# A change to a kernel

A Trainium2 kernel in raw Bass. Each change is traced through the code before it is run; then its result is given, and at the end why.

## The inputs

From the reference program:

~~~python
D_MODEL = 2048
BATCH = 1
SEQ = 512
DEPTH = 1
GRID_W = 64
ROPE_THETA = 10000.0
Q_BLOCK = 128
EPS = 1e-6
HEAD_DIM = 128
HA = 8
HKV = 2
G_A = HA // HKV
HB = 8
QK_NOPE = 128
QK_ROPE = 64
V_DIM = 128
KV_RANK = 512
QK_B = QK_NOPE + QK_ROPE
W_QA = HA * HEAD_DIM
W_KA = HKV * HEAD_DIM
W_VA = HKV * HEAD_DIM
W_QB = HB * QK_B
W_CKV = KV_RANK
W_KPE = QK_ROPE
W_IN = W_QA + W_KA + W_VA + W_QB + W_CKV + W_KPE
MIX_A = HA * HEAD_DIM
MIX_B = HB * V_DIM
MIX_W = MIX_A + MIX_B
D_FF = 4 * D_MODEL
N_MOD = 6
kernel_name = "hybrid_gqa_mla_axialrope_block"
_drawn_inputs = setup_inputs
def setup_inputs(seed: int = 0) -> dict:
    key = jax.random.key(seed)
    ks = jax.random.split(key, 20)
    f = jnp.float32
    def w(k, shape, fan_in):
        return jax.random.normal(k, shape, f) * (fan_in ** -0.5)
    def gain(k, shape):
        return 1.0 + 0.05 * jax.random.normal(k, shape, f)
    L = DEPTH
    return {
        "x": jax.random.normal(ks[0], (BATCH, SEQ, D_MODEL), f),
        "c": jax.random.normal(ks[1], (BATCH, D_MODEL), f),
        "w_ada": w(ks[2], (L, D_MODEL, N_MOD * D_MODEL), D_MODEL),
        "b_ada": 0.02 * jax.random.normal(ks[3], (L, N_MOD * D_MODEL), f),
        "g_pre_attn": gain(ks[4], (L, D_MODEL)),
        "w_in": w(ks[5], (L, D_MODEL, W_IN), D_MODEL),
        "g_q_a": gain(ks[6], (L, HEAD_DIM)),
        "g_k_a": gain(ks[7], (L, HEAD_DIM)),
        "g_ckv": gain(ks[8], (L, KV_RANK)),
        "w_kv_b": w(ks[9], (L, KV_RANK, HB * (QK_NOPE + V_DIM)), KV_RANK),
        "g_out_a": gain(ks[10], (L, MIX_A)),
        "g_out_b": gain(ks[11], (L, MIX_B)),
        "w_out": w(ks[12], (L, MIX_W, D_MODEL), MIX_W),
        "g_post_attn": gain(ks[13], (L, D_MODEL)),
        "g_pre_mlp": gain(ks[14], (L, D_MODEL)),
        "w_mlp_in": w(ks[15], (L, D_MODEL, D_FF), D_MODEL),
        "w_mlp_out": w(ks[16], (L, D_FF, D_MODEL), D_FF),
        "g_post_mlp": gain(ks[17], (L, D_MODEL)),
    }
def setup_inputs(seed=0):
    import zlib
    import numpy as np
    out = dict(_drawn_inputs(seed))
    spreads = {}
    factors = {'g_pre_attn': 7.518,
     'g_q_a': 8.0,
     'g_k_a': 8.0,
     'g_ckv': 3.505,
     'g_out_a': 3.224,
     'g_out_b': 3.352}
    for name, (base, spread) in spreads.items():
        noise = np.random.default_rng([zlib.crc32(name.encode()), seed]).standard_normal(out[name].shape)
        drawn = base * np.exp(spread * noise) if base else spread * noise
        out[name] = __import__('jax').numpy.asarray(drawn.astype(out[name].dtype))
    for name, factor in factors.items():
        out[name] = (out[name] * factor).astype(out[name].dtype)
    return out
~~~

## The kernel

This version passes the check below. Parts that the changes do not touch are left out, as marked.

~~~python
import math
from contextlib import ExitStack
import numpy as np
import concourse.bass as bass
from concourse import mybir
F32, F32R = mybir.dt.float32, mybir.dt.float32r
ACT, ALU, AX = mybir.ActivationFunctionType, mybir.AluOpType, mybir.AxisListType
P = 128
T = 512
NT = T // P
D = 2048
KD = D // P
COLS = 512
NB = D // COLS
QROWS = 2
RING = 4
HEADS = 8
RANK = 512
KR = RANK // P
ROPE_B = 64
D_FF = 4 * D
GROUPS = 8
FCH = D_FF // GROUPS // P
EPS = 1e-6
SCALE_A = 1.0 / math.sqrt(128)
SCALE_B = 1.0 / math.sqrt(128 + ROPE_B)
# ... lines 27 to 35 stand in the diff
def w_after(c):
    return {1: 0, 3: 1, 5: 2, 6: 3} if c < NB else {1: 0, 3: 1, 5: 2}
# ... lines 38 to 45 left out
    after = [u for u, w in w_after(c).items() if w == i][0]
# ... lines 47 to 49 left out
PROJ_RAW = phase_raw(MODS) + 3
PROJ_W = start_n(MODS, 0)
PROJ_BLOCKS = 4
def has_third(b, j):
    return b in (1, PROJ_BLOCKS) or j < 4
def proj_raw(b, j):
    return PROJ_RAW + sum(2 + has_third(c, i) for c in range(1, b + 1) for i in range(UNITS_D) if c < b or i < j)
KV_RAW = proj_raw(PROJ_BLOCKS + 1, 0)
KV_W = PROJ_W + PROJ_BLOCKS * UNITS_D
# ... lines 59 to 84 left out
class At:
    depth = RING
    def __init__(self, const, i=None, per=0):
        assert per % RING == 0
        self.const, self.i, self.per = const, i, per
    def slot(self):
        return self.const % RING
    def count(self, times=1, more=0, each=1):
# ... lines 93 to 103 stand in the diff
    def step(self, instruction):
        instruction.then_inc(self.sem, 1)
        self.n += 1
        self.engine.wait_ge(self.sem, self.loop + self.n)
    def enter(self, i, per):
        self.loop, self.at, self.per = i * per, self.n, per
# ... lines 110 to 112 left out
def build(nc, a, out, x1_dram, y_dram):
    with ExitStack() as ctx:
        sem = lambda name: ctx.enter_context(nc.semaphore(name))
        base, KB = 16512, 1024
        room = ctx.enter_context(nc.sbuf_tensor("room", [P, 53000], F32))
        def sb(name, kb, shape, dtype=F32):
            size = int(np.prod(shape)) * 4
            assert int(kb * KB) + size <= 53000 * 4, name
            return nc.alloc_sbuf_tensor_at(name, [P] + list(shape), dtype, offset=base + int(kb * KB))
# ... lines 122 to 127 left out
        ident = small("ident", [P])
        rot = small("rot", [P])
        ones = small("ones", [P])
# ... lines 131 to 138 left out
        mod_m = small("mod_m", [2 * KD])
# ... lines 140 to 151 left out
        hi = [sb(f"hi{i}", 20 + 4 * i, [QROWS, COLS], F32R) for i in range(RING)]
        lo = [sb(f"lo{i}", 36 + 4 * i, [QROWS, COLS], F32R) for i in range(RING)]
        x_tok = [sb(f"x_tok{t}", at, [D]) for t, at in enumerate((148, 156, 180, 116))]
# ... lines 155 to 161 stand in the diff
        for name, at in (("q", 100), ("qr", 178)):
            stage[name] = (sb(f"{name}_hi", at, [2, T], F32R), sb(f"{name}_lo", at + 4, [2, T], F32R))
        o_hi, o_lo = sb("o_hi", 52, [KD, T], F32R), sb("o_lo", 84, [KD, T], F32R)
        h2_hi, h2_lo = sb("h2_hi", 52, [KD, T], F32R), sb("h2_lo", 84, [KD, T], F32R)
        x_t = sb("x_t", 116, [KD, T])
        x_at = lambda k: x_t[:, KD - 1 - k, :]
# ... lines 168 to 176 stand in the diff
        x_res = sb("x_res", 148, [NT, D])
        start_acc = [sb(f"start_acc{i}", at, [COLS]) for i, at in enumerate((188, 190, 192, 202, 148, 150, 152, 154))]
        sum_at = lambda s, q: start_acc[(4 if s >= 2 else 0) + 2 * (s % 2) + q]
        q_park = sb("q_park", 156, [4, T])
        mod_acc = [sb(f"mod_acc{i}", at, [HALF]) for i, at in enumerate((180, 152, 180, 180))]
# ... lines 182 to 186 left out
        tok = sb("tok", 194, [NT, COLS])
# ... lines 188 to 190 left out
        c_hi, c_lo = sb("c_hi", 186, [KR, T], F32R), sb("c_lo", 148, [KR, T], F32R)
# ... lines 192 to 214 left out
        psum = ctx.enter_context(nc.psum_tensor("bank", [P, 8, COLS], F32))
        bank = [psum[:, i, :] for i in range(8)]
        sets = (bank[0:4], bank[4:8])
# ... lines 218 to 228 left out
        x_d = a["x"].rearrange("b (t p) d -> (b t) p d", p=P)
# ... lines 230 to 235 left out
        raw_used, hi_ready, w_used = sems("raw_used hi_ready w_used")
        dve_own, pool_own = sems("dve_own pool_own")
        x_landed = [sem(f"x_landed{i}") for i in range(NT)]
        vec_landed, const_landed, tab_landed, ones_ready = sems("vec_landed const_landed tab_landed ones_ready")
        vec_turned, vec_ready, exp_c = sems("vec_turned vec_ready exp_c")
        half_summed, heads_out, bias_added = sems("half_summed heads_out bias_added")
        x_sq, x_var, x_sqrt, x_normed, x_turned, x_t_ready = sems("x_sq x_var x_sqrt x_normed x_turned x_t_ready")
        mod_summed, mod_reduced, mod_read = sems("mod_summed mod_reduced mod_read")
        cols_ready, h_hi_ready, h_ready = sems("cols_ready h_hi_ready h_ready")
        copied, c_sq, var_ready, sqrt_ready, rstd_ready = sems("copied c_sq var_ready sqrt_ready rstd_ready")
        tok_ready, turned, turned_out = sems("tok_ready turned turned_out")
        kr_copied, kr_turned, kr_sum, kr_hi_done, kr_ready = sems("kr_copied kr_turned kr_sum kr_hi_done kr_ready")
        c_hi_done, c_ready, kg_hi_done, kg_ready = sems("c_hi_done c_ready kg_hi_done kg_ready")
        q_hi_done, k_hi_done, qk_ready, v_hi_done, v_ready = sems("q_hi_done k_hi_done qk_ready v_hi_done v_ready")
        s_done, nb_ready, exp_done, rt_ready, p_act_ready, p_dve_ready = sems("s_done nb_ready exp_done rt_ready p_act_ready p_dve_ready")
# ... lines 251 to 272 left out
        TURNS = [4, 4, 4, 2, 4]
# ... lines 274 to 279 stand in the diff
        def at_out(n, j):
            r = 3 * j if j < 4 else 2 * j + 4
            if isinstance(n, int):
                return At(OUT_RAW + OUT_RAW_N * n + r), At(OUT_W + OUT_W_N * n + j)
            return At(OUT_RAW + r, n, OUT_RAW_N), At(OUT_W + j, n, OUT_W_N)
# ... lines 285 to 293 left out
        def gate_units(g, j):
# ... lines 295 to 299 left out
            ks = [g * 2 + i // 2] + ([2 * (GROUPS - 1) + i // 2] if first else [])
# ... lines 301 to 323 left out
        def _(sp):
# ... lines 325 to 342 left out
            def start_weights(c, i):
# ... lines 344 to 351 left out
                sp.wait_ge(raw_used, at.count(1, 1 - at.depth))
                for to, width, cols in parts:
                    dst = raw[at.slot()][:].rearrange("p q n -> p (q n)")[:, to:to + 4 * width].rearrange("p (q n) -> p q n", q=4)
# ... lines 355 to 360 stand in the diff
            for i in range(3):
# ... lines 362 to 368 stand in the diff
                            sp.dma_start(raw[at.slot()][:, q, :].rearrange("p (h e) -> p h e", h=HEADS),
                                         q_b[j, :, q, :, P:P + ROPE_B]).then_inc(raw_landed[at.slot()], 16)
# ... lines 371 to 488 left out
            for t in range(NT):
                for half in range(2):
                    sp.wait_ge(out_ready, 4 * t + 2 * half + 2)
                    cols = slice(half * D // 2, (half + 1) * D // 2)
                    sp.dma_start(out_d[t][:, cols], x1_back[t][:, cols]).then_inc(out_saved, 16)
            sp.wait_ge(out_saved, 16 * 2 * NT)
        landings = [0] * START_RING
        landed_at = {}
        twice = [start_w(c, i) for c in range(NB) for i in range(3)] + [start_w(c, 2) for c in range(NB, MODS)]
# ... lines 498 to 504 stand in the diff
            if at.const < OUT_RAW:
                assert at.i is None
                value = landed_at[at.const]
            else:
                slot = at.slot()
# ... lines 510 to 512 left out
            engine.wait_ge(raw_landed[at.slot()], value)
        @block.scalar
        def _(act):
            def split_hi(r, w, pairs=None):
                wait_raw(act, r)
                if w.i is not None or w.const >= RING:
                    act.wait_ge(w_used, w.count(1, 1 - RING))
                for dst, src in (pairs or [(hi[w.slot()][:], raw[r.slot()][:])]):
# ... lines 521 to 529 stand in the diff
                act.wait_ge(x_var, t + 1)
                nc.scalar.activation(stat_s[:, t, 0:1], stat_v[:, t, 0:1], ACT.Sqrt).then_inc(x_sqrt, 1)
            for t in range(NT):
                act.wait_ge(x_landed[t], 16)
# ... lines 534 to 543 left out
            def start_w_hi(c, i):
                at, w = StartAt(start_w(c, i)), At(start_n(c, i))
                flat = lambda x: x[:].rearrange("p q n -> p (q n)")
                dst, src = flat(hi[w.slot()]), flat(raw[at.slot()])
                if c < NB:
                    n = HALF if i < 3 else COLS
                    split_hi(at, w, [(dst[:, 0:n], src[:, 0:n])])
                elif i < 2:
                    split_hi(at, w)
                else:
                    dup = dst[:, 0:COLS].rearrange("p (k m e) -> p k m e", k=4, m=2)
                    one = src[:, 0:4 * ROPE_B].rearrange("p (k e) -> p k e", k=4)
                    split_hi(at, w, [(dup[:, :, m, :], one) for m in range(2)] + [(dst[:, COLS:HALF], src[:, 4 * ROPE_B:4 * ROPE_B + COLS])])
            def start_h(c):
                act.wait_ge(cols_ready, c + 1)
                if c >= NB:
                    act.wait_ge(w_used, start_n(c - NB, 3) + 1)
                for j in range(4):
# ... lines 562 to 567 stand in the diff
                            ins = nc.scalar.activation(dst, x_at(k), ACT.Copy, scale=g)
                        else:
                            ins = nc.scalar.activation(dst, x_at(k), ACT.Identity, scale=g, bias=b)
                    ins.then_inc(h_hi_ready, 1)
# ... lines 572 to 580 stand in the diff
            for c in range(1, NB):
# ... lines 582 to 594 left out
            for c in range(NB + 1, MODS):
                start_w_hi(c, 0)
                start_h(c)
# ... lines 598 to 604 stand in the diff
                    act.dma_start(rot[:], a["rot"]).then_inc(tab_landed, 16)
                    act.dma_start(tab_t[:], a["tab_t"]).then_inc(tab_landed, 16)
                    act.dma_start(tab_a[:], a["tab_a"]).then_inc(tab_landed, 16)
# ... lines 608 to 619 stand in the diff
                elif b <= 4:
                    for t in range(NT):
                        nc.scalar.activation(tok[:, t, :], s[t][:], ACT.Copy).then_inc(copied, 1)
                elif b <= 6:
                    for n in range(4):
                        nc.scalar.activation(k_nope[:, 4 * (b - 5) + n, :], s[n][:], ACT.Copy).then_inc(copied, 1)
                else:
                    for t in range(NT):
                        dst = v_lat[:, t, 4 * (b - 7):4 * (b - 7) + 4, :].rearrange("p h e -> p (h e)")
                        nc.scalar.activation(dst, s[t][:], ACT.Copy).then_inc(copied, 1)
            def turned_copy(b):
                for n in range(TURNS[b]):
                    act.wait_ge(turned, TURNS_SUM[b] + n + 1)
                    src = sets[b % 2][n][:]
                    if b == 0:
                        k = 3 * KD + 2 * HEADS + n
                        nc.scalar.activation(ckv[:, n, :], src, ACT.Copy, scale=gains[:, k:k + 1]).then_inc(turned_out, 1)
                    elif b == 3:
                        nc.scalar.activation(k_gqa[:, n, :], src, ACT.Copy).then_inc(turned_out, 1)
                    else:
# ... lines 640 to 646 stand in the diff
                    split_hi(*proj_at(b, j))
                    if b == 1 and j == 0:
                        act.wait_ge(w_used, PROJ_W)
                        nc.scalar.activation(tmp[0][:], bank[4][:], ACT.Copy).then_inc(kr_copied, 1)
                        nc.scalar.activation(q_o[:, HEADS + QH, :], bank[5][:], ACT.Copy, scale=SCALE_B).then_inc(heads_out, 1)
# ... lines 652 to 663 left out
                    if j == 5 and b == 1:
                        act.wait_ge(rstd_ready, 1)
                        for t in range(NT):
                            nc.scalar.activation(tok[:, t, :], sets[0][t][:], ACT.Copy, scale=rstd[:, t, 0:1]).then_inc(copied, 1)
                    if j == 7 and b == 1:
# ... lines 669 to 678 stand in the diff
                    act.wait_ge(s_done, H * 4 - 4)
                if grp:
                    act.wait_ge(bias_added, QH)
                nc.scalar.activation(flat(stage["q"][0][:, bass.ds(h & 1, 1), :]), flat(q_o[:, bass.ds(h + grp * HEADS, 1), :]), ACT.Copy).then_inc(q_hi_done, 1)
            def stage_k(h, pair=None):
                if pair is not None:
                    nc.scalar.activation(flat(stage["qr"][0][:, bass.ds(pair & 1, 1), :]), flat(q_rot[:, bass.ds(pair, 1), :]), ACT.Copy)
                nc.scalar.activation(flat(stage["k"][0][:, bass.ds(h & 1, 1), :]), flat(k_nope[:, bass.ds(h, 1), :]), ACT.Copy).then_inc(k_hi_done, 1)
            def values_hi(dst, g):
# ... lines 688 to 693 stand in the diff
                    b = 4 + (j - 3) // 2
                    act.wait_ge(w_used, KV_W if b == 4 else KV_W + 2 * (b - 4))
                    if b == 4:
                        act.wait_ge(turned, TURNS_SUM[4])
                    copy_out(b)
                if j == 6:
                    act.wait_ge(mod_read, MODS + 2)
# ... lines 701 to 703 left out
                if j == 4:
                    nc.scalar.activation(kg_hi[:], k_gqa[:], ACT.Copy).then_inc(kg_hi_done, 1)
# ... lines 706 to 710 left out
            values_hi(vg1, 1)
# ... lines 712 to 722 stand in the diff
            def stage_values(h):
                nc.scalar.activation(stage["v"][0][:].rearrange("p (c e) -> p c e", c=NT), v_lat[:, :, bass.ds(h, 1), :].rearrange("p t a e -> p t (a e)"),
                                     ACT.Copy).then_inc(v_hi_done, 1)
            def exp(t, H):
                act.wait_ge(nb_ready, H * 4 + (t + 1))
                nc.scalar.activation(prob[:, t, :], bank[t][:], ACT.Exp, bias=top[:, t:t + 1], accum_out=total[:, t:t + 1]).then_inc(exp_done, 1)
# ... lines 729 to 739 left out
            def attend(cur, nxt, after, pair=None):
# ... lines 741 to 759 left out
                if nxt:
                    exp(1, nxt[2])
                    normalise(0, nxt[2])
                    exp(2, nxt[2])
                    normalise(1, nxt[2])
# ... lines 765 to 777 stand in the diff
            attend(A(HEADS - 2), A(HEADS - 1), B(0), 0)
            attend(A(HEADS - 1), B(0), B(1))
            with act.Fori(0, HEADS // 2 - 1) as p:
# ... lines 781 to 787 stand in the diff
            act.wait_ge(s_done, 4 * 2 * HEADS)
            act.wait_ge(pt_done, 4 * 2 * HEADS)
            for k in range(KD):
                if k == KD - 1:
                    act.wait_ge(o_done, 2 * HEADS)
                nc.scalar.activation(o_hi[:, k, :], q_o[:, k, :], ACT.Copy, scale=gains[:, 3 * KD + k:3 * KD + k + 1]).then_inc(o_hi_done, 1)
# ... lines 794 to 935 left out
        def _(dve):
            own = Chain(dve, dve_own)
            tt, ts, stt = nc.vector.tensor_tensor, nc.vector.tensor_scalar, nc.vector.scalar_tensor_tensor
            def split_lo(r, w, pairs=None):
                dve.wait_ge(hi_ready, w.count(1, 1))
                for dst, src, high in (pairs or [(lo[w.slot()][:], raw[r.slot()][:], hi[w.slot()][:])]):
                    ins = tt(dst, src, high.bitcast(F32), ALU.subtract)
                ins.then_inc(raw_used, 1)
# ... lines 944 to 998 left out
            def columns(c):
                dve.wait_ge(mod_reduced, c + 1)
                src, cb = bank[7][:, 4 * (c % 2):4 * (c % 2) + 4], c % NB
                if c < NB:
                    own.step(tt(gsc_a[:, cb, :], src, bias[:, KD + 4 * cb:KD + 4 * cb + 4], ALU.add))
                    dve.sem_inc(mod_read, 1)
                    stt(gsc_a[:, cb, :], gsc_a[:, cb, :], 1.0, gains[:, KD + 4 * cb:KD + 4 * cb + 4], ALU.add, ALU.mult).then_inc(cols_ready, 1)
                else:
                    own.step(tt(shf_a[:, cb, :], src, bias[:, 4 * cb:4 * cb + 4], ALU.add))
                    dve.sem_inc(mod_read, 1)
                    dve.sem_inc(cols_ready, 1)
# ... lines 1010 to 1027 left out
            def x_scale(t):
                dve.wait_ge(x_sqrt, t + 1)
                own.step(nc.vector.reciprocal(rstd[:, t, 0:1], stat_s[:, t, 0:1]))
                ts(x_tok[t][:], x_tok[t][:], rstd[:, t, 0:1], None, ALU.mult).then_inc(x_normed, 1)
            def norm_x(u):
                if u % 2:
                    t = u // 2
                    dve.wait_ge(x_sq, t + 1)
                    ts(stat_v[:, t, 0:1], stat[:, t, 0:1], 1.0 / D, EPS, ALU.mult, ALU.add).then_inc(x_var, 1)
                    if t:
# ... lines 1038 to 1044 stand in the diff
                    if u in w_after(s - 1):
                        start_w_lo(s - 1, w_after(s - 1)[u])
                return at
            for s in range(MODS):
# ... lines 1049 to 1054 stand in the diff
            h_low(4 * MODS - 3)
            start_w_lo(MODS - 1, 1)
            h_low(4 * MODS - 2)
# ... lines 1058 to 1079 left out
            def add_bias(at, k):
# ... lines 1081 to 1087 left out
                ins.then_inc(raw_used, 1)
                dve.wait_ge(raw_used, at.count(1, 1))
# ... lines 1090 to 1096 stand in the diff
                        nc.vector.tensor_copy(mod_m[:, 0:8], sets[0][0][:, 0:8]).then_inc(mod_read, 1)
                    if b < PROJ_BLOCKS:
                        modulate_wide(at.plus(1), UNITS_D * ((b - 1) % 2) + j, mod_acc[(b - 1) // 2][:], b % 2 == 1 and j == 0)
# ... lines 1100 to 1189 left out
            def modulate_out(n, j, at=None):
                at = at or at_out(n, j)[0]
                if j >= 4:
                    modulate_wide(at.plus(1), n * 4 + (j - 4), mod_acc[3][:], False)
                    return
                acc = ga_acc[:, bass.ds(n & 1, 1), :].rearrange("p a n -> p (a n)") if not isinstance(n, int) else ga_acc[:, n & 1, :]
                for m in range(2):
                    modulate(at.plus(1 + m), 2 * j + m, acc)
                if j == 3:
                    dve.sem_inc(ga_summed, 1)
            def out_units(n, js):
                for j in js:
                    split_lo(*at_out(n, j))
                    modulate_out(n, j)
            def next_out_units(n):
                for j in range(4):
                    r = at_out(n, j)[0].plus(OUT_RAW_N)
                    split_lo(r, at_out(n, j)[1].plus(OUT_W_N))
                    if j == 2:
                        combine(n)
# ... lines 1210 to 1219 stand in the diff
                cut = lambda x: x.rearrange("p (c e) -> p c e", c=NT)
                tt(cut(stage["v"][1][:]), src.rearrange("p t a e -> p t (a e)"), cut(stage["v"][0][:].bitcast(F32)), ALU.subtract).then_inc(v_ready, 1)
# ... lines 1222 to 1224 left out
            def invert(t, H):
                dve.wait_ge(exp_done, H * 4 + (t + 1))
# ... lines 1227 to 1236 left out
            def attend(cur, nxt, after, pair=None):
# ... lines 1238 to 1259 left out
                if nxt:
                    if cur[0] or not after or after[0]:
                        row_max(2, nxt[2])
                        invert(1, nxt[2])
                        row_max(3, nxt[2])
                    invert(2, nxt[2])
# ... lines 1266 to 1278 stand in the diff
                attend(A(h), A(h + 1), A(h + 2))
# ... lines 1280 to 1282 left out
            with dve.Fori(0, HEADS // 2 - 1) as p:
                own.enter(p, 4)
                attend(B(2 * p), B(2 * p + 1), B(2 * p + 2), p + 1)
# ... lines 1286 to 1292 stand in the diff
            own.step(nc.vector.memset(mod_acc[3][:], 0.0))
            for k in range(KD):
                dve.wait_ge(o_hi_done, k + 1)
                stt(o_lo[:, k, :], q_o[:, k, :], gains[:, 3 * KD + k:3 * KD + k + 1], o_hi[:, k, :].bitcast(F32), ALU.mult, ALU.subtract).then_inc(o_ready, 1)
            dve.wait_ge(sq_reduced, 1)
            own.step(ts(stat_v[:, 0:2, :], bank[7][:, 16:24].rearrange("p (g t) -> p g t", g=2), 1.0 / (HEADS * P), EPS, ALU.mult, ALU.add))
            dve.sem_inc(r_var, 1)
# ... lines 1300 to 1555 left out
        def _(pe):
            mm = nc.tensor.matmul
            def unit_tokens(w, acc, act_hi, act_lo, k0, first, last):
# ... lines 1559 to 1567 left out
            def unit_columns(w, acc, act_hi, act_lo, k0, first, last):
# ... lines 1569 to 1576 left out
                ins.then_inc(w_used, 1)
            pe.wait_ge(const_landed, 16)
            pe.wait_ge(vec_landed, 16 * 7)
# ... lines 1580 to 1589 stand in the diff
                if s:
                    pe.wait_ge(mod_read, s)
                for j in range(4):
                    for m in range(2):
                        c = 4 * (s % 2) + j
                        ins = mm(bank[7][:, c:c + 1], sum_at(s, m)[:, j * P:(j + 1) * P], ones[:, 0:1], start=m == 0, stop=m == 1)
                ins.then_inc(mod_reduced, 1)
# ... lines 1597 to 1615 left out
            def rotary_unit(cb):
# ... lines 1617 to 1619 left out
                for kk in range(4):
                    k = 4 * cb + kk
                    for m in range(2):
                        wh, wl = (x[s][:].rearrange("p q n -> p (q n)")[:, m * COLS + kk * P:m * COLS + (kk + 1) * P] for x in (hi, lo))
                        mm(bank[4 + m][:], wh, h_hi[:, k, :], start=k == 0, stop=False)
                        mm(bank[4 + m][:], wh, h_lo[:, k, :], start=False, stop=False)
# ... lines 1626 to 1656 stand in the diff
                    pe.wait_ge(heads_out, 4)
                latent_unit(cb, 0)
                latent_unit(cb, 1)
                if cb < NB - 1:
                    reduce_start(NB + 1 + cb)
                if cb == 0:
                    pe.wait_ge(heads_out, 6)
# ... lines 1664 to 1674 left out
            for b in range(1, PROJ_BLOCKS + 1):
                for j in range(UNITS_D):
                    w = PROJ_W + UNITS_D * (b - 1) + j
                    pe.wait_ge(raw_used, proj_raw(b, j) + 1)
# ... lines 1679 to 1685 stand in the diff
                            pe.wait_ge(copied, 4 * (b - 1))
                            if b == 4:
                                pe.wait_ge(mod_read, MODS + 1)
# ... lines 1689 to 1700 left out
                    if j == 4 and b == 4:
# ... lines 1702 to 1707 left out
                        ins.then_inc(mod_reduced, 1)
                    if j == 6:
                        if b >= 3:
                            pe.wait_ge(mod_read, MODS + b - 2)
# ... lines 1712 to 1737 stand in the diff
                if t == 0:
                    pe.wait_ge(qk_ready, H + 1)
                one = lambda x, i: x[:, bass.ds(i, 1), :].rearrange("p a n -> p (a n)")
                cut = lambda x, i: x[:, i, t * P:(t + 1) * P]
                qh, ql = (cut(x, at % 2) for x in stage["q"])
                kh, kl = (one(x, at % 2 if grp else h // 4) for x in stage["k"])
                mm(bank[t][:], qh, kh, start=True, stop=False)
                mm(bank[t][:], qh, kl, start=False, stop=False)
                ins = mm(bank[t][:], ql, kh, start=False, stop=not grp)
                if grp:
                    rh, rl = (cut(x, at // 2 % 2) for x in stage["qr"])
                    krh, krl = (x[:, at % 2, :] for x in (kr_hi, kr_lo))
                    mm(bank[t][:], rh, krh, start=False, stop=False)
                    mm(bank[t][:], rh, krl, start=False, stop=False)
                    ins = mm(bank[t][:], rl, krh, start=False, stop=True)
                ins.then_inc(s_done, 1)
            def turn_probs(t, H):
# ... lines 1755 to 1763 left out
                for c in range(NT):
# ... lines 1765 to 1773 stand in the diff
                if nxt:
                    for t in range(1, NT):
# ... lines 1776 to 1781 stand in the diff
                    v = slice(c * P, (c + 1) * P)
                    mm(bank[6][:], vh[:, v], pt_hi[:, c, :], start=c == 0, stop=False)
                    mm(bank[6][:], vh[:, v], pt_lo[:, c, :], start=False, stop=False)
                    ins = mm(bank[6][:], vl[:, v], pt_hi[:, c, :], start=False, stop=c == NT - 1)
# ... lines 1786 to 1794 stand in the diff
            attend(HEADS - 1, (1, 0, HEADS, 0), vg1, 2)
# ... lines 1796 to 1945 left out
        def _(pool):
            own = Chain(pool, pool_own)
# ... lines 1948 to 1954 stand in the diff
            own.step(nc.gpsimd.memset(kr_lo[0:64, 1, :].bitcast(F32), 0.0))
            def add_squares(H, grp):
# ... lines 1957 to 1959 left out
                tt(sq_sum[:, grp, :], sq_sum[:, grp, :], sq[:], ALU.add).then_inc(sq_ready, 1)
            pool.wait_ge(mod_reduced, MODS + 3)
# ... lines 1962 to 2032 left out
~~~

## The check

Each version is built for the chip and then run in the instruction-level simulator with its race detector on. The run must end, and the outputs must be finite and agree with the reference within bounds. A version can fail by a data race, a semaphore race, a deadlock, NaN or inf, wrong values, a read of memory that it has not written, or a refusal by the build. The simulator fills memory that was never written with NaN and refuses most reads of bytes that still belong to an earlier tile. The race detector takes semaphore waits and drains, with what follows from them, as order. Queue order serves between TensorE's matmuls and transposes, except in the row-tile case below; on another engine it does not order a compute instruction's write after an earlier compute instruction's read, whatever the distance. It also counts as data races, when nothing orders them, two engines on one PSUM bank and 32-partition quadrant, reads included; two matmuls from different row tiles of one tiling mode into one bank and quadrant; and two Pool instructions in which different Q7 cores both read or both write the same 16 partitions, the cores being counted from each operand's start partition. A wait on an engine's compute instruction covers its earlier compute instructions. Most reads of SBUF or PSUM bytes last written under another tensor's name are refused, padding included.

## Change 1, to the kernel above

~~~diff
--- before.py
+++ after.py
@@ -27,9 +27,8 @@
 SH_A, SC_A, GT_A, SH_M, SC_M, GT_M = [i * D for i in range(6)]
 UNITS_D = KD // QROWS
 TURN_BANK = (4, 5, 7, 4)
-X_BANKS = (0, 1, 2, 3, 4, 5, 6, 3, 4, 5, 6, 7, 4, 5, 6, 7)
-ROT_BANKS = (4, 5, 7, 6)
-START_RING = 2 * RING
+X_BANKS = (0, 1, 2, 3, 4, 5, 6, 7, 4, 5, 6, 7, 4, 5, 6, 7)
+START_RING, PROJ_RING = 2 * RING, 6
 HALF = 2 * COLS
 QH = 7
 MODS = 2 * NB
@@ -93,11 +92,15 @@
         fixed = times * (self.const // each) + more
         return fixed if self.i is None else self.i * (times * self.per // each) + fixed
     def plus(self, n):
-        return At(self.const + n, self.i, self.per)
+        return type(self)(self.const + n, self.i, self.per)
 class StartAt(At):
     depth = START_RING
     def slot(self):
         return (self.const - PROJ_RAW) % START_RING
+class ProjAt(At):
+    depth = PROJ_RING
+    def slot(self):
+        return (self.const - PROJ_RAW) % PROJ_RING
 class Chain:
     def __init__(self, engine, sem):
         self.engine, self.sem, self.n, self.loop = engine, sem, 0, 0
@@ -155,7 +158,7 @@
         h_hi, h_lo = sb("h_hi", 52, [KD, T], F32R), sb("h_lo", 84, [KD, T], F32R)
         prob = sb("prob", 52, [NT, T])
         kg_hi, kg_lo = sb("kg_hi", 60, [2, T], F32R), sb("kg_lo", 64, [2, T], F32R)
-        vg1 = (sb("vg1_hi", 156, [T], F32R), sb("vg1_lo", 158, [T], F32R))
+        vg1 = (sb("vg1_hi", 164, [T], F32R), sb("vg1_lo", 166, [T], F32R))
         k_nope = sb("k_nope", 68, [HEADS, T])
         v_lat = sb("v_lat", 84, [NT, HEADS, P])
         stage = {"v": (sb("v_hi", 108, [T], F32R), sb("v_lo", 110, [T], F32R)), "k": (kg_hi, kg_lo)}
@@ -168,9 +171,9 @@
         q_o = sb("q_o", 116, [2 * HEADS, T])
         z_tok = sb("z_tok", 116, [NT, D])
         q_rot = sb("q_rot", 148, [HEADS // 2, T])
-        k_gqa = sb("k_gqa", 156, [2, T])
-        v_gqa = sb("v_gqa", 160, [NT, 2, P])
-        kr_hi, kr_lo = sb("kr_hi", 164, [2, T], F32R), sb("kr_lo", 168, [2, T], F32R)
+        k_gqa = sb("k_gqa", 164, [2, T])
+        v_gqa = sb("v_gqa", 168, [NT, 2, P])
+        kr_hi, kr_lo = sb("kr_hi", 156, [2, T], F32R), sb("kr_lo", 160, [2, T], F32R)
         ckv = sb("ckv", 172, [KR, T])
         sq = sb("sq", 172, [T])
         sq_sum = sb("sq_sum", 174, [2, T])
@@ -274,6 +277,8 @@
         STATS = {1: 1, 2: 4, 3: 4, 4: 2}
         TURNS_SUM = [int(np.sum(TURNS[:b])) for b in range(len(TURNS) + 1)]
         w_q = a["w_in"].rearrange("l (k p) n -> (l k) p n", p=P)[:, :, Q_B:Q_B + 192 * HEADS].rearrange("k p (h e) -> k p h e", h=HEADS)
+        def raw_at(b, j):
+            return (ProjAt if b < PROJ_BLOCKS else At)(proj_raw(b, j))
         def bias_row(b, j):
             return {1: 0, 2: UNITS_D, 3: UNITS_D + 4}[b] + j
         block = ctx.enter_context(nc.Block())
@@ -355,6 +360,8 @@
                     sp.dma_start(dst, w_in4[c % NB, :, :, cols]).then_inc(raw_landed[at.slot()], 16)
             for s in range(MODS):
                 for u in range(UNITS_D):
+                    if s == 0 and u % 2 == 0:
+                        sp.dma_start(x_tok[u // 2][:], x_d[u // 2]).then_inc(x_landed[u // 2], 16)
                     load(StartAt(start_mod(s, u)), w_ada[u, :, :, (SC_A if s < NB else SH_A) + COLS * (s % NB):][:, :, 0:COLS])
                     if s and u in w_after(s - 1):
                         start_weights(s - 1, w_after(s - 1)[u])
@@ -362,7 +369,7 @@
                 start_weights(MODS - 1, i)
             for b in range(1, PROJ_BLOCKS + 1):
                 for j in range(UNITS_D):
-                    at = At(proj_raw(b, j))
+                    at = raw_at(b, j)
                     if PROJ[b] == "rot":
                         sp.wait_ge(raw_used, at.count(1, 1 - RING))
                         for q in range(QROWS):
@@ -498,7 +505,7 @@
         twice += [proj_raw(PROJ_BLOCKS, j) for j in range(UNITS_D)] + [KV_RAW + 2 * j for j in range(KV_UNITS)]
         for r in range(OUT_RAW):
             two = r in twice
-            slot = (StartAt if r < PROJ_RAW else At)(r).slot()
+            slot = (StartAt if r < PROJ_RAW else ProjAt if r < proj_raw(PROJ_BLOCKS, 0) else At)(r).slot()
             landings[slot] += 32 if two else 16
             landed_at[r] = landings[slot]
         def wait_raw(engine, at):
@@ -521,9 +528,7 @@
                     ins = nc.scalar.activation(dst, src, ACT.Copy)
                 ins.then_inc(hi_ready, 1)
             def proj_at(b, j):
-                return At(proj_raw(b, j)), At(PROJ_W + UNITS_D * (b - 1) + j)
-            for t in range(NT):
-                act.dma_start(x_tok[t][:], x_d[t]).then_inc(x_landed[t], 16)
+                return raw_at(b, j), At(PROJ_W + UNITS_D * (b - 1) + j)
             act.wait_ge(vec_ready, 2)
             nc.scalar.activation(silu_t[:], gains[:, 0:KD], ACT.Exp, scale=-1.0).then_inc(exp_c, 1)
             def x_root(t):
@@ -562,6 +567,8 @@
                     n, k = 4 * c + j, (4 * c + j) % KD
                     if n >= 4:
                         act.wait_ge(h_ready, n - 3)
+                    if c < NB:
+                        act.wait_ge(x_t_ready, n + 1)
                     g, b = gsc_a[:, c % NB, j:j + 1], shf_a[:, c % NB, j:j + 1]
                     for dst in (h_f32[j][:], h_hi[:, k, :]):
                         if c < NB:
@@ -572,9 +579,9 @@
             def head_park(h, dst):
                 act.wait_ge(w_used, start_n(NB - 1, h // 2) + 1)
                 nc.scalar.activation(dst, bank[h][:], ACT.Copy, scale=SCALE_B).then_inc(heads_out, 1)
+            start_w_hi(0, 0)
             x_copies(0)
             start_h(0)
-            start_w_hi(0, 0)
             for i in range(1, 4):
                 x_copies(i)
                 start_w_hi(0, i)
@@ -598,7 +605,7 @@
                 if c == NB + 1:
                     act.wait_ge(h_hi_ready, KD + 8)
                     act.wait_ge(heads_out, 4)
-                    nc.scalar.activation(q_o[:, HEADS:HEADS + 4, :], q_park[:], ACT.Copy)
+                    nc.scalar.activation(q_o[:, HEADS:HEADS + 4, :], q_park[:], ACT.Copy).then_inc(heads_out, 1)
                 start_w_hi(c, 1)
                 start_w_hi(c, 2)
                 if c == NB + 1:
@@ -608,12 +615,13 @@
                     act.dma_start(tab_b[:], a["tab_b"]).then_inc(tab_landed, 16)
                     act.dma_start(g_q[:], a["g_q_a"].partition_broadcast(P)[:, 0, :]).then_inc(tab_landed, 16)
                     act.dma_start(g_k[:], a["g_k_a"].partition_broadcast(P)[:, 0, :]).then_inc(tab_landed, 16)
-            def copy_out(b):
-                s = sets[b % 2]
+            def copy_out(b, s=None):
+                s = s or sets[b % 2]
                 if b == 0:
                     for t in range(NT):
                         nc.scalar.activation(tok[:, t, :], s[t][:], ACT.Square, accum_out=stat[:, t, 0:1]).then_inc(c_sq, 1)
                 elif b == 3:
+                    act.wait_ge(raw_used, proj_raw(PROJ_BLOCKS, 0))
                     for t in range(NT):
                         nc.scalar.activation(tok[:, t, 0:2 * P], s[t][:, 0:2 * P], ACT.Copy)
                         nc.scalar.activation(v_gqa[:, t, :, :].rearrange("p g e -> p (g e)"), s[t][:, 2 * P:4 * P], ACT.Copy).then_inc(copied, 1)
@@ -640,7 +648,7 @@
                         nc.scalar.activation(q_o[:, 4 * (b - 1) + n, :], src, ACT.Copy, scale=SCALE_A).then_inc(turned_out, 1)
             def rot_copy(n):
                 act.wait_ge(turned, TURNS_SUM[4] + n + 1)
-                nc.scalar.activation(q_rot[:, n, :], bank[ROT_BANKS[n]][:], ACT.Copy, scale=SCALE_B).then_inc(turned_out, 1)
+                nc.scalar.activation(q_rot[:, n, :], bank[n][:], ACT.Copy, scale=SCALE_B).then_inc(turned_out, 1)
             roots = 0
             for b in range(1, PROJ_BLOCKS + 1):
                 for j in range(UNITS_D):
@@ -669,10 +677,6 @@
                         act.wait_ge(kr_sum, 1)
                         nc.scalar.activation(kr_hi[0:64, 0, :], tmp[0][0:64, :], ACT.Copy)
                         nc.scalar.activation(kr_hi[64:128, 1, :], tmp[0][64:128, :], ACT.Copy).then_inc(kr_hi_done, 1)
-            act.wait_ge(turned_out, TURNS_SUM[1])
-            act.wait_ge(tok_ready, 4 * 3)
-            for k in range(KR):
-                nc.scalar.activation(c_hi[:, k, :], ckv[:, k, :], ACT.Copy).then_inc(c_hi_done, 1)
             flat = lambda x: x.rearrange("p a n -> p (a n)")
             def stage_q(grp, h, H):
                 if not isinstance(H, int) or H >= 2:
@@ -688,6 +692,11 @@
                 nc.scalar.activation(dst[0][:].rearrange("p (c e) -> p c e", c=NT), v_gqa[:, :, g, :], ACT.Copy).then_inc(v_hi_done, 1)
             for j in range(KV_UNITS):
                 split_hi(At(KV_RAW + 2 * j), At(KV_W + j))
+                if j == 0:
+                    act.wait_ge(turned_out, TURNS_SUM[1])
+                    act.wait_ge(tok_ready, 4 * 3)
+                    for k in range(KR):
+                        nc.scalar.activation(c_hi[:, k, :], ckv[:, k, :], ACT.Copy).then_inc(c_hi_done, 1)
                 if j == 2:
                     turned_copy(3)
                 if j % 2 and j >= 3:
@@ -712,11 +721,9 @@
             split_hi(*at_out(0, 0))
             act.wait_ge(w_used, KV_W + 6)
             copy_out(7)
+            for n in range(4):
+                rot_copy(n)
             split_hi(*at_out(0, 1))
-            split_hi(*at_out(0, 2))
-            act.wait_ge(w_used, KV_W + 8)
-            copy_out(8)
-            split_hi(*at_out(0, 3))
             def out_his(n, js):
                 for j in js:
                     split_hi(*at_out(n, j))
@@ -765,13 +772,12 @@
                     exp(NT - 1, nxt[2])
             A = lambda h: (0, h, h)
             B = lambda h: (1, h, h + HEADS)
-            for n in range(3):
-                rot_copy(n)
             for t in range(NT):
                 exp(t, 0)
                 if 0 < t < 3:
                     normalise(t - 1, 0)
-            rot_copy(3)
+            act.wait_ge(w_used, KV_W + 8)
+            copy_out(8, sets[1])
             attend(A(0), A(1), A(2))
             with act.Fori(1, HEADS - 2) as h:
                 attend(A(h), A(h + 1), A(h + 2))
@@ -781,7 +787,9 @@
                 attend(B(2 * p), B(2 * p + 1), B(2 * p + 2), p + 1)
                 attend(B(2 * p + 1), B(2 * p + 2), B(2 * p + 3))
             attend(B(HEADS - 2), B(HEADS - 1), None)
+            split_hi(*at_out(0, 2))
             attend(B(HEADS - 1), None, None)
+            split_hi(*at_out(0, 3))
             act.wait_ge(pv_done, 2 * HEADS)
             head_out(2 * HEADS)
             head_squares(2 * HEADS)
@@ -1038,7 +1046,7 @@
                         x_scale(t - 1)
             def between(s):
                 def at(u):
-                    if u == 0:
+                    if u == 1 and s > 1:
                         columns(s - 1)
                     if u in (2, 3, 4, 5):
                         h_low(4 * (s - 1) + u - 2)
@@ -1049,6 +1057,7 @@
                 modulate_start(s, between(s) if s else norm_x)
                 if s == 0:
                     x_scale(NT - 1)
+                    columns(0)
             columns(MODS - 1)
             start_w_lo(MODS - 1, 0)
             h_low(4 * MODS - 4)
@@ -1090,7 +1099,7 @@
             for b in range(1, PROJ_BLOCKS + 1):
                 heads = {2: 4, 3: 4, 4: 2}.get(b)
                 for j in range(UNITS_D):
-                    at = At(proj_raw(b, j))
+                    at = raw_at(b, j)
                     split_lo(at, At(PROJ_W + UNITS_D * (b - 1) + j))
                     if j == 0 and b == 4:
                         dve.wait_ge(mod_reduced, MODS + 1)
@@ -1210,10 +1219,6 @@
                     modulate_out(n + 1, j, r)
             values_lo(vg1, 1, 2)
             out_units(0, range(2))
-            dve.wait_ge(mod_reduced, MODS + 3)
-            own.step(nc.vector.tensor_copy(mod_m[:, 16:24], bank[6][:, 0:8]))
-            dve.sem_inc(mod_read, 1)
-            out_units(0, range(2, 3))
             def stage_values(h, H):
                 dve.wait_ge(v_hi_done, H - (HEADS - 3))
                 src = v_lat[:, :, bass.ds(h, 1), :]
@@ -1266,13 +1271,14 @@
                     invert(NT - 1, nxt[2])
             A = lambda h: (0, h, h)
             B = lambda h: (1, h, h + HEADS)
-            split_lo(*at_out(0, 3))
             for t in range(NT):
                 row_max(t, 0)
                 if t:
                     invert(t - 1, 0)
             invert(NT - 1, 0)
-            modulate_out(0, 3)
+            dve.wait_ge(mod_reduced, MODS + 3)
+            own.step(nc.vector.tensor_copy(mod_m[:, 16:24], bank[6][:, 0:8]))
+            dve.sem_inc(mod_read, 1)
             attend(A(0), A(1), A(2))
             with dve.Fori(1, HEADS - 2) as h:
                 own.enter(h - 1, 2)
@@ -1286,7 +1292,9 @@
                 attend(B(2 * p + 1), B(2 * p + 2), B(2 * p + 3))
             own.leave(HEADS // 2 - 1)
             attend(B(HEADS - 2), B(HEADS - 1), None)
+            out_units(0, range(2, 3))
             attend(B(HEADS - 1), None, None)
+            out_units(0, range(3, 4))
             own.step(tt(gsc_m[:], mod_m[:, 0:KD], bias[:, SC_M // P:SC_M // P + KD], ALU.add))
             own.step(stt(gsc_m[:], gsc_m[:], 1.0, gains[:, 2 * KD:3 * KD], ALU.add, ALU.mult))
             tt(shf_m[:, 0:8], mod_m[:, KD:KD + 8], bias[:, SH_M // P:SH_M // P + 8], ALU.add)
@@ -1580,10 +1588,12 @@
             width = 3 * KD + 2 * HEADS + KR
             nc.tensor.transpose(bank[4][:, 0:width], vec_rows[0:width, 0, :], ident[0:width, 0:width]).then_inc(vec_turned, 1)
             nc.tensor.transpose(bank[5][:, 0:6 * KD], vec_rows[0:6 * KD, 1, :], ident[0:6 * KD, 0:6 * KD]).then_inc(vec_turned, 1)
-            def turn_x(cb):
-                for k in range(4 * cb, 4 * cb + 4):
+            def turn_x(k, t):
+                return nc.tensor.transpose(bank[X_BANKS[k]][:, t * P:(t + 1) * P], x_tok[t][:, k * P:(k + 1) * P], ident[:])
+            def turn_xs(ks):
+                for k in ks:
                     for t in range(NT):
-                        ins = nc.tensor.transpose(bank[X_BANKS[k]][:, t * P:(t + 1) * P], x_tok[t][:, k * P:(k + 1) * P], ident[:])
+                        ins = turn_x(k, t)
                     ins.then_inc(x_turned, 1)
             def reduce_start(s):
                 pe.wait_ge(mod_summed, s + 1)
@@ -1626,31 +1636,32 @@
                         ins = mm(bank[4 + m][:], wl, h_hi[:, k, :], start=False, stop=k == KD - 1)
                 ins.then_inc(w_used, 1)
             pe.wait_ge(vec_ready, 2)
-            pe.wait_ge(x_normed, NT)
-            turn_x(0)
-            pe.wait_ge(x_t_ready, 4)
-            turn_x(1)
             pe.wait_ge(ones_ready, 1)
-            reduce_start(0)
+            for t in range(NT):
+                if t == NT - 1:
+                    reduce_start(0)
+                pe.wait_ge(x_normed, t + 1)
+                for k in range(7):
+                    ins = turn_x(k, t)
+                    if t == NT - 1:
+                        ins.then_inc(x_turned, 1)
+            pe.wait_ge(mod_read, 1)
+            turn_xs([7])
             head_unit(0, 0)
             pe.wait_ge(x_t_ready, 8)
-            pe.wait_ge(mod_read, 1)
-            turn_x(2)
+            turn_xs(range(8, 12))
             head_unit(0, 1)
             pe.wait_ge(x_t_ready, 12)
-            turn_x(3)
+            turn_xs(range(12, KD))
             pe.wait_ge(x_t_ready, KD)
+            reduce_start(1)
             head_unit(0, 2)
-            reduce_start(1)
             head_unit(0, 3)
             for cb in range(1, NB):
                 head_unit(cb, 0)
                 head_unit(cb, 1)
-                if cb == NB - 1:
-                    reduce_start(NB)
+                reduce_start(cb + 1)
                 head_unit(cb, 2)
-                if cb < NB - 1:
-                    reduce_start(cb + 1)
                 head_unit(cb, 3)
             for cb in range(NB):
                 if cb == 0:
@@ -1679,7 +1690,7 @@
                     if j == 0:
                         if b == 1:
                             pe.wait_ge(kr_copied, 1)
-                            pe.wait_ge(heads_out, HEADS)
+                            pe.wait_ge(heads_out, HEADS + 1)
                             pe.wait_ge(mod_read, MODS)
                         else:
                             pe.wait_ge(turned_out, TURNS_SUM[b - 1])
@@ -1712,26 +1723,26 @@
                         turn(b - 1)
             def turn_rot(n):
                 for t in range(NT):
-                    ins = nc.tensor.transpose(bank[ROT_BANKS[n]][:, t * P:(t + 1) * P], tok[:, t, n * P:(n + 1) * P], ident[:])
+                    ins = nc.tensor.transpose(bank[n][:, t * P:(t + 1) * P], tok[:, t, n * P:(n + 1) * P], ident[:])
                 ins.then_inc(turned, 1)
-            for i, b in enumerate((5, 6, 7, 8)):
+            def latent_out(b, j, s):
+                pe.wait_ge(raw_used, KV_RAW + 2 * (2 * (b - 5) + j) + 1)
+                unit = unit_columns if b < 7 else unit_tokens
+                unit(At(KV_W + 2 * (b - 5) + j), s, c_hi, c_lo, 2 * j, j == 0, j == 1)
+            for b in (5, 6, 7):
                 pe.wait_ge(copied, 4 * (b - 1))
                 if b == 5:
                     pe.wait_ge(turned_out, TURNS_SUM[4])
                     pe.wait_ge(c_ready, KR)
                 for j in range(2):
-                    pe.wait_ge(raw_used, KV_RAW + 2 * (2 * i + j) + 1)
-                    unit = unit_columns if b < 7 else unit_tokens
-                    unit(At(KV_W + 2 * i + j), sets[b % 2], c_hi, c_lo, 2 * j, j == 0, j == 1)
-            pe.wait_ge(mod_summed, MODS + 3)
+                    latent_out(b, j, sets[b % 2])
+            pe.wait_ge(tok_ready, 4 * 4)
+            pe.wait_ge(copied, 4 * 7)
+            for n in range(4):
+                turn_rot(n)
             pe.wait_ge(copied, 4 * 8)
-            for n in range(8):
-                ins = mm(bank[6][:, n:n + 1], mod_acc[2][:, n * P:(n + 1) * P], ones[:, 0:1], start=True, stop=True)
-            ins.then_inc(mod_reduced, 1)
-            pe.wait_ge(tok_ready, 4 * 4)
-            for n in range(3):
-                turn_rot(n)
-            pe.wait_ge(copied, 4 * 9)
+            latent_out(8, 0, sets[1])
+            pe.wait_ge(turned_out, TURNS_SUM[5])
             pe.wait_ge(kr_ready, 1)
             pe.wait_ge(kg_ready, 1)
             def scores(grp, h, H, t, at):
@@ -1765,9 +1776,17 @@
                     ins = nc.tensor.transpose(bank[TURN_BANK[t]][:, c * P:(c + 1) * P], prob[:, t, c * P:(c + 1) * P], ident[:])
                 ins.then_inc(p_turned, 1)
             def attend(H, nxt, values, values_n):
+                if H == 0:
+                    pe.wait_ge(exp_done, 1)
+                    scores(*nxt[0:3], 0, nxt[3])
+                    pe.wait_ge(mod_summed, MODS + 3)
+                    pe.wait_ge(copied, 4 * 9)
+                    for n in range(8):
+                        ins = mm(bank[6][:, n:n + 1], mod_acc[2][:, n * P:(n + 1) * P], ones[:, 0:1], start=True, stop=True)
+                    ins.then_inc(mod_reduced, 1)
                 turn_probs(0, H)
                 turn_probs(1, H)
-                if nxt:
+                if H and nxt:
                     scores(*nxt[0:3], 0, nxt[3])
                 turn_probs(2, H)
                 turn_probs(3, H)
@@ -1776,6 +1795,8 @@
                         scores(*nxt[0:3], t, nxt[3])
                 pe.wait_ge(pt_done, H * 4 + 4)
                 pe.wait_ge(v_ready, values_n)
+                if H == 0:
+                    pe.wait_ge(mod_read, MODS + 3)
                 pe.wait_ge(o_done, H)
                 vh, vl = values
                 for c in range(NT):
@@ -1786,9 +1807,7 @@
                 ins.then_inc(pv_done, 1)
             for t in range(NT):
                 scores(0, 0, 0, t, 0)
-            pe.wait_ge(mod_read, MODS + 3)
-            turn_rot(3)
-            pe.wait_ge(turned_out, TURNS_SUM[5])
+            latent_out(8, 1, sets[1])
             vg0 = stage["v"]
             for h in range(HEADS - 1):
                 attend(h, (0, h + 1, h + 1, h + 1), *((vg0, 1) if h < HEADS // 2 else (vg1, 2)))
@@ -1948,7 +1967,7 @@
             tt = nc.gpsimd.tensor_tensor
             nc.gpsimd.memset(ones[:], 1.0).then_inc(ones_ready, 1)
             pool.wait_ge(ones_ready, 1)
-            pool.wait_ge(raw_used, PROJ_RAW)
+            pool.wait_ge(heads_out, HEADS)
             own.step(nc.gpsimd.memset(kr_hi[64:128, 0, :].bitcast(F32), 0.0))
             own.step(nc.gpsimd.memset(kr_hi[0:64, 1, :].bitcast(F32), 0.0))
             own.step(nc.gpsimd.memset(kr_lo[64:128, 0, :].bitcast(F32), 0.0))
~~~

### Trace

**Step 1. The hunks in order.**
- X_BANKS[7] goes from bank 3 to bank 7; ROT_BANKS goes; PROJ_RING = 6; `plus` keeps its type; ProjAt is new.
- `vg1`, `k_gqa` move to 164, `v_gqa` to 168, `kr_hi`/`kr_lo` to 156/160. `q_rot` (148) is context.
- `raw_at` serves SP, ACT and DVE; landings follow it.
- The x loads move from ACT to SP.
- `start_h` waits on `x_t_ready`; `start_w_hi(0, 0)` is earlier.
- The `q_park` copy increments `heads_out`; PE waits for 9; Pool's memsets wait for 8.
- `copy_out` takes a bank set; block 3 waits on `raw_used`.
- `rot_copy` uses banks 0 to 3 and moves ahead of `copy_out(8)`; `c_hi` is built after the first KV split.
- `columns` moves to u == 1; `columns(0)` follows phase 0.
- PE: x transposes by token tile, reduce_start earlier, block 8 split around the scores, `mod_acc[2]` reduction inside `attend(0)`.

**Step 2. Do the raw rings hand over cleanly?** With 8 mod loads in each of 8 phases, 25 weight units and the final 3, PROJ_RAW comes to 92, a multiple of 4, if the unseen phase count follows `w_after`. Entering ProjAt: n = 0..5 take slots 0..5, last held by n-8. The depth-6 wait of a load (its body is unseen, `start_weights` shows the form) covers n-6. Blocks 1 to 3 hold 24+20+20 = 64 raws. The last four, n = 60..63, sit in slots 0..3. Block 4 starts at n = 64, slot 156 % 4 = 0, and its `1 - RING` wait needs n = 60 used. Each next one matches likewise. `landings` uses the same class, and `plus` now keeps it. The rings agree.

**Step 3. The start phase.** Can s = 2, u = 0 overwrite `x_tok[0]` (148) with `start_acc[4]` before PE has transposed it, now that `columns(1)` comes later? At s = 1, u = 6, `start_w_lo(0, 3)` waits for the hi of unit 3, which ACT issues after `x_copies(3)`, which copies the last transposes. That orders the reads. For s = 4, accumulator 4 was read by reduce_start(2); `columns(2)` at s = 3, u = 1 waited `mod_reduced` 3.

Bank 7: reduce_start(0), DVE `columns(0)`, `mod_read` 1, then `turn_xs([7])`; k = 11 follows `x_t_ready` 8, k = 15 follows 12, reduce_start(1) follows KD. Banks 0 to 6 are copied before the heads use them: `h_ready` for c = 0 now rests on `x_t_ready` 4, and banks 4, 5, 6 have the KD wait. No cycle appears: reduce_start(0) needs the sums of phase 0 and stands behind `x_normed` 3, and phase 0 needs nothing that PE issues after the two `vec_turned` transposes.

**Step 4. `heads_out` and 156 to 164.** Seven heads are parked, four of them in `q_park` (156 to 164). Heads 4 to 6 fit `q_o` rows 12 to 14 after `start_h(NB)`; their calls are in left-out lines. The `q_park` copy then brings 8 and head QH 9, matching PE's `HEADS + 1`. Pool's wait for 8 therefore follows the last read of `q_park`, so `kr_hi` and `kr_lo` may take those bytes. The `heads_out` 6 wait before the rotary banks still includes heads 4 and 5 in that order.

**Step 5. 164 to 172.** `v_gqa` and `k_gqa` follow `act.wait_ge(raw_used, proj_raw(PROJ_BLOCKS, 0))`, after which no six-slot raw is live. The addresses of raw 4 and 5 are unseen, but this wait covers both. `vg1` lies on `k_gqa` as it did at 156.

**Step 6. The moved rotary copies.** Who else uses the destination? `q_rot = sb("q_rot", 148, [HEADS // 2, T])` is 4 x 512 x 4 = 8 KiB, bytes 148 to 156. `c_lo` is `sb("c_lo", 148, [KR, T], F32R)`, 4 x 512 x 4 = 8 KiB, the same 148 to 156. Row n of one is exactly row n of the other. Before the change ACT ran `copy_out(8)` behind `w_used` KV_W + 8, so every latent unit had read `c_lo` before `rot_copy(0)`.

Now ACT runs `wait w_used KV_W + 6`, `copy_out(7)`, then `for n in range(4): rot_copy(n)`. Each copy waits only for `turned, TURNS_SUM[4] + n + 1`. PE issues `turn_rot(0..3)` after units of blocks 5 to 7, then `pe.wait_ge(copied, 4 * 8)` and `latent_out(8, 0, sets[1])`. That call passes `c_hi, c_lo, 2 * j`, so it reads `c_lo` rows 0 and 1.

**Step 7. Is anything ordering the two?** `copied` 32 is the last copy of `copy_out(7)`, which stands before the rotary copies in ACT's queue, so it says nothing of them. In the other direction, ACT waits for `turned`, raised before `latent_out(8, 0)`. The `turned_out` wait comes only after that unit. Hence ACT's write of `q_rot[:, 0, :]` and PE's read of `c_lo[:, 0, :]` are unordered. By the Trainium skill's architecture page engines run in parallel and only semaphores order them. Both become free at `copied` 32, so they also overlap in time, provided the raw of unit 6 is ready.

Then `latent_out(8, 1, sets[1])` runs after `turned_out, TURNS_SUM[5]`. All four `q_rot` rows are written, and it reads `c_lo` rows 2 and 3: ordered, but bytes last written under the name `q_rot`. That is a second fault, met later.

**Step 8. The remaining places.** `turn_rot` into banks 0 to 3 follows `copied` 28, the copy-out of block 6, and the scores follow `turned_out`. Block 8 uses banks 4 to 7 after `copied` 32. In `attend(0)`, bank 6 is written after `copied` 36, read by DVE after `mod_reduced`, and written by the value product after `mod_read` MODS + 3. The score into bank 0 waits `exp_done` 1. ACT's `copy_out(8)` precedes its `attend(A(0))`, so `copied` 36 closes no cycle. Delayed out units 2 and 3 keep their order on both engines.

**Step 9. Weighing.** The overlap of `q_rot` and `c_lo` is certain from printed lines. The first meeting is `rot_copy(0)` against `latent_out(8, 0)`, a write and a read on two engines with no path between them on any schedule. The stale-name read in unit 1 comes behind it; a stale-name refusal in unit 0 is the rival report should the write land first. The forecast is a data race on bytes 148 to 156 KiB.

Verdict before the run: it fails with a data race (chance of passing: 4 in 100).

### Result

The version read memory that it had not written, or went out of bounds.

~~~text
RuntimeError: Attempt to read data for sbuf tensor c_lo_151 (id: 109) accessed memory that's potentially conflicting with
  - q_rot_115 (line 124, 
~~~

## Trying a fix

Steps 6 and 7 found this overlap. The message, cut after "line 124,", reports a `c_lo` read meeting `q_rot`, both at 148. A repair needs separate bytes, keeping the moved copies: put `c_lo` at 172, on `ckv`, row for row, consumed as `c_lo` is built.

~~~diff
--- before.py
+++ after.py
@@ -192,5 +192,5 @@
         h_f32 = [sb(f"h_f32_{i}", 194 + 2 * i, [T]) for i in range(4)]
         tmp = [sb(f"tmp{i}", 202 + 2 * i, [COLS]) for i in range(2)]
-        c_hi, c_lo = sb("c_hi", 186, [KR, T], F32R), sb("c_lo", 148, [KR, T], F32R)
+        c_hi, c_lo = sb("c_hi", 186, [KR, T], F32R), sb("c_lo", 172, [KR, T], F32R)
         pt_hi, pt_lo = sb("pt_hi", 186, [NT, T], F32R), sb("pt_lo", 194, [NT, T], F32R)
         ga_acc = sb("ga_acc", 202, [2, COLS])
~~~

`c_lo` then fills 172 to 180 and `q_rot` keeps 148 to 156, so neither latent unit of block 8 meets it. Each row is likely subtracted in place after `c_hi_done`. The risk is the left-out first writes of `sq` and `sq_sum`: they must follow unit 1. ACT passes `w_used` KV_W + 8 and Pool waits for `mod_reduced` MODS + 3, which likely covers them. A pass is more likely than not. Chance of passing: 73 in 100.

The patched version passed the check.

The run confirms that separate bytes for `q_rot` and `c_lo` clear the check; it was not run on a chip. The patch cures the fault, adds no wait and keeps the moved copies, giving up only `ckv` surviving its subtraction. That subtraction and the first writes of `sq` and `sq_sum` were guessed from left-out lines. "they must follow unit 1" is too wide: `sq`, at 172 to 174, covers row 0, last read by unit 0.

## Why change 1 failed

The rule comes from the check's text: most reads of bytes last written under another tensor's name are refused. In the first kernel the rotary copies followed `act.wait_ge(w_used, KV_W + 8)`, so every latent unit had already read `c_lo`. A chip would be harmed too: by the code's own waits, the second unit of block 8 multiplies by rotary queries in place of the low latent part.

The trace in hindsight. Steps 6 and 7 found the cause; step 9 forecast the wrong report of it. It rightly called the byte overlap certain, and no semaphore orders `rot_copy(0)` against `latent_out(8, 0)`. But it put the stale read behind that pair, and that the checker would report a race before refusing the bytes was assumed.

Step 7 already held the stronger fact: the read in `latent_out(8, 1, sets[1])` is ordered after all four copies, so it finds replaced bytes on every schedule. An ordered read of replaced bytes is a stale read, not a race. The one rival report that step 9 allowed was a refusal in unit 0 "should the write land first", though unit 1 needs no such luck. The cut message does not say which unit made the refused read.

The unordered pair in unit 0 is a real second hazard. The patched version does not have it, since the two tensors no longer share bytes.

To carry over. When a copy is moved ahead of the last reader of a buffer that shares its bytes, look for a semaphore path that puts the overwrite before a read. If one exists, the read finds replaced bytes on every schedule, and a refusal can be the report even where an unordered pair stands beside it. If no path orders the two either way, they race.
